# A change to a kernel

A Trainium2 kernel in Tile. Each change is traced through the code before it is run; then its result is given, and at the end why.

## The inputs

From the reference program:

~~~python
D_MODEL = 2048
BATCH = 1
SEQ = 512
DEPTH = 1
DEC_BATCH = 8
DEC_SEQ = 1
PAST_LEN = 2048
PAGE_SIZE = 128
N_META = 16
HG_WIDTH = D_MODEL // 2
AT_WIDTH = D_MODEL - HG_WIDTH
HG_DK = 128
HG_DV = 128
HG_HEADS = HG_WIDTH // HG_DV
HG_KW = HG_HEADS * HG_DK
AT_DQK = 64
AT_DV = 2 * AT_DQK
AT_HEADS = AT_WIDTH // AT_DV
AT_QKW = AT_HEADS * 2 * AT_DQK
N_BUCKETS = 32
MAX_DISTANCE = 128
MAX_EXACT = N_BUCKETS // 2
CHUNK = 64
Q_BLOCK = 128
RMS_EPS = 1e-6
NEG_INF = -1e30
PROJ_WIDTHS = [HG_KW, HG_KW, HG_WIDTH, HG_WIDTH, AT_QKW, AT_QKW, AT_WIDTH, AT_WIDTH]
D_IN = sum(PROJ_WIDTHS)
SPLIT_OFFSETS = [int(v) for v in np.cumsum(PROJ_WIDTHS)[:-1]]
kernel_name = "hymba_hgrn2_diffattn_decode_step"
_drawn_inputs = setup_inputs
def setup_inputs(seed: int = 0) -> dict:
    key = jax.random.key(seed)
    ks = jax.random.split(key, 16)
    n_pages = PAST_LEN // PAGE_SIZE
    n_phys = (5 * DEC_BATCH * n_pages + 3) // 4
    perm = jax.random.permutation(ks[5], n_phys)[:DEC_BATCH * n_pages]
    page_table = perm.reshape(DEC_BATCH, n_pages).astype(jnp.int32)
    f32 = jnp.float32
    return {
        "x_prompt": jax.random.normal(ks[0], (BATCH, SEQ, D_MODEL), f32),
        "x_sample": jax.random.normal(ks[1], (DEC_BATCH, DEC_SEQ, D_MODEL), f32),
        "cache_k": jax.random.normal(ks[2], (DEPTH, n_phys, PAGE_SIZE, AT_HEADS, 2 * AT_DQK), f32),
        "cache_v": jax.random.normal(ks[3], (DEPTH, n_phys, PAGE_SIZE, AT_HEADS, AT_DV), f32),
        "state_hgrn": 0.3 * jax.random.normal(ks[4], (DEPTH, DEC_BATCH, HG_HEADS, HG_DK, HG_DV), f32),
        "page_table": page_table,
        "meta_tokens": jax.random.normal(ks[6], (N_META, D_MODEL), f32),
        "rel_bias": 0.1 * jax.random.normal(ks[7], (N_BUCKETS, AT_HEADS), f32),
        "hgrn_lb": 0.1 * jax.random.normal(ks[8], (DEPTH + 1, HG_KW), f32),
        "norm_g": 1.0 + 0.02 * jax.random.normal(ks[9], (DEPTH, D_MODEL), f32),
        "w_in": jax.random.normal(ks[10], (DEPTH, D_MODEL, D_IN), f32) * D_MODEL ** -0.5,
        "hgrn_norm_g": 1.0 + 0.02 * jax.random.normal(ks[11], (DEPTH, HG_DV), f32),
        "diff_norm_g": 1.0 + 0.02 * jax.random.normal(ks[12], (DEPTH, AT_DV), f32),
        "diff_lambda": 0.1 * jax.random.normal(ks[13], (DEPTH, 4, AT_DQK), f32),
        "w_out": jax.random.normal(ks[14], (DEPTH, D_MODEL, D_MODEL), f32) * D_MODEL ** -0.5,
        "final_norm_g": 1.0 + 0.02 * jax.random.normal(ks[15], (D_MODEL,), f32),
    }
def setup_inputs(seed=0):
    import zlib
    import numpy as np
    out = dict(_drawn_inputs(seed))
    spreads = {}
    factors = {'rel_bias': 2.863,
     'hgrn_norm_g': 6.319,
     'diff_norm_g': 8.0,
     'diff_lambda': 8.0,
     'final_norm_g': 2.722}
    for name, (base, spread) in spreads.items():
        noise = np.random.default_rng([zlib.crc32(name.encode()), seed]).standard_normal(out[name].shape)
        drawn = base * np.exp(spread * noise) if base else spread * noise
        out[name] = __import__('jax').numpy.asarray(drawn.astype(out[name].dtype))
    for name, factor in factors.items():
        out[name] = (out[name] * factor).astype(out[name].dtype)
    return out
~~~

## The kernel

This version passes the check below. Parts that the changes do not touch are left out, as marked.

~~~python
import math
from contextlib import ExitStack
import numpy as np
import concourse.bass as bass
import concourse.tile as tile
from concourse import mybir
from concourse._compat import with_exitstack
F32 = mybir.dt.float32
F32R = mybir.dt.float32r
U32 = mybir.dt.uint32
I32 = mybir.dt.int32
AF = mybir.ActivationFunctionType
ALU = mybir.AluOpType
AX = mybir.AxisListType
P = 128
D = 2048
KC = D // P
SEQ = 512
NS = 8
NM = 16
CK = NM + SEQ + NS
CQ = SEQ + NS
S0 = SEQ
K0 = NM + SEQ
NKEY = NM + SEQ
H = 8
NPG = 16
NPHYS = 160
CHUNK = 64
EPS = 1e-6
NEG = -1e30
LAM_INIT = 0.8 - 0.6 * math.exp(-0.3 * 0)
W = 656
def rel_bucket(n):
    n = np.maximum(n, 0)
    nl = np.maximum(n, 16).astype(np.float32)
    large = 16 + (np.log(nl / np.float32(16)) / np.float32(math.log(128 / 16)) * np.float32(16)).astype(np.int32)
    return np.where(n < 16, n, np.minimum(large, 31))
def shape_constants():
    ident = np.eye(P, dtype=np.float32)
    t = np.arange(P)
    pair = ((t[:, None] // CHUNK == t[None, :] // CHUNK) & (t[:, None] <= t[None, :])).astype(np.float32)
# ... lines 43 to 45 left out
    scan[:, K0:] = 0.0
    cst = np.concatenate([ident, pair, scan], axis=1)
    x = np.arange(W)
    dist = 400 - np.where(x < 528, x, x - W)
# ... lines 50 to 56 left out
OF = W
NOH = W + 3 * P
class Counted:
    def __init__(self, eng, clock, name):
        self.eng, self.clock, self.name = eng, clock, name
# ... lines 62 to 80 left out
def ap_dtype(ap):
    return ap.dtype
@with_exitstack
def layer_kernel(ctx: ExitStack, tc: tile.TileContext, A):
    nc = tc.nc
    PSUM = bass.MemoryType.PSUM
    cp = ctx.enter_context(tc.tile_pool(name="const", bufs=1))
    big = ctx.enter_context(tc.tile_pool(name="big", bufs=1))
    wp = ctx.enter_context(tc.tile_pool(name="wp", bufs=2))
    mp = ctx.enter_context(tc.tile_pool(name="mp", bufs=1))
    sm = ctx.enter_context(tc.tile_pool(name="sm", bufs=2))
    psd = ctx.enter_context(tc.tile_pool(name="psd", bufs=3, space=PSUM))
    pst = ctx.enter_context(tc.tile_pool(name="pst", bufs=2, space=PSUM))
    pss = ctx.enter_context(tc.tile_pool(name="pss", bufs=2, space=PSUM))
    psv = ctx.enter_context(tc.tile_pool(name="psv", bufs=1, space=PSUM))
    dr = ctx.enter_context(tc.tile_pool(name="dr", bufs=1, space=bass.MemoryType.DRAM))
    clock = {"pe": 0.0, "dve": 0.0, "act": 0.0}
    V, G, T = Counted(nc.vector, clock, "dve"), nc.gpsimd, Counted(nc.tensor, clock, "pe")
    load, store = nc.sync.dma_start, nc.scalar.dma_start
    class Act(Counted):
        def __getattr__(self, op):
            return getattr(self.eng, op) if op == "preload_act_table_set" else Counted.__getattr__(self, op)
    S = Act(nc.scalar, clock, "act")
    EXPLN = "natural_log_exp_and_others"
    S.preload_act_table_set(EXPLN)
    def tp(name):
        return pst.tile([P, 512], F32, name=name, tag="tp")
    def sc(name):
        return pss.tile([P, 512], F32, name=name, tag="sc")
    pre = ctx.enter_context(ExitStack())
    hw = pre.enter_context(tc.tile_pool(name="pre", bufs=1))
    ident = cp.tile([P, P], F32, name="ident")
    load(out=ident, in_=A["cst"][:, 0:P])
    xn = [P, P, P, P, NM + NS]
    xs = [None] * 5
    def load_x(j):
        xs[j] = hw.tile([P, D], F32, name=f"x{j}", tag=f"L{j % 4}")
        load(out=xs[j], in_=A["x_prompt"][0, j * P:(j + 1) * P, :])
    grow = hw.tile([1, D], F32, name="grow", tag="grow")
    store(out=grow, in_=A["norm_g"])
    rowg = hw.tile([KC, P], F32, name="rowg", tag="rowg")
    store(out=rowg, in_=A["norm_g"][0].rearrange("(k p) -> k p", p=P))
    xs4 = hw.tile([NM + NS, D], F32, name="x4", tag="L3")
# ... lines 124 to 128 left out
    ones = cp.tile([P, P], F32, name="ones")
    G.memset(ones, 1.0)
    eps = cp.tile([P, 1], F32, name="eps")
    G.memset(eps, EPS)
    gB = hw.tile([P, D], F32, name="gB", tag="gB")
    warm = psv.tile([P, 512], F32, name="warm", tag="pv")
    def keep_warm(n):
        for _ in range(n):
            T.matmul(warm[:, :P], ones, ones, start=True, stop=True)
    GK = 4
    NPB = 6
    NG = KC // GK
    LEAD = 3
    def win(o):
        return A["w_in"][0, :, o * P:(o + 1) * P]
    HQ, HF, HI, HG, AQ, AK, AV, AG = (8 * i for i in range(8))
    blocks = []
    MID = NM + SEQ // 2
# ... lines 147 to 161 left out
    NIN = len(blocks)
    for n in range(KC):
        blocks.append((f"o{n}", A["w_out"][0, :, n * P:(n + 1) * P], ((0, 256), (256, CQ))))
    NB = len(blocks)
    raws, parts, psums = {}, {}, {}
    def load_raw(i):
        b, z = divmod(i, 2)
        if b < NB:
            raws[i] = wp.tile([P, KC // 2, P], F32, name="raw", tag="raw", bufs=3)
            load(out=raws[i], in_=blocks[b][1][z * D // 2:(z + 1) * D // 2, :].rearrange("(k p) n -> p k n", p=P))
    def split(u):
# ... lines 173 to 176 left out
        raw = raws[i][:, z * GK:(z + 1) * GK, :]
        hi = wp.tile([P, GK, P], F32R, name="hi", tag="hi", bufs=4)
        lo = wp.tile([P, GK, P], F32R, name="lo", tag="lo", bufs=4)
        S.copy(hi, raw)
        (V if lo_on_dve(b, g) else G).tensor_tensor(lo, raw, hi.bitcast(F32), op=ALU.subtract)
        parts[u] = (hi, lo)
        if z == NG // 2 - 1:
            load_raw(i + 3)
    def lo_on_dve(b, g):
        return b == 1 or (0 < b < 8 and g % 2 == 0) or (b >= NIN and g == 1)
    def group(u, mh, ml, only=None):
        b, g = divmod(u, NG)
        halves = blocks[b][2]
        if b not in psums:
            psums[b] = [psd.tile([P, c1 - c0], F32, name="ps", tag="ps") for c0, c1 in halves]
        hi, lo = parts[u] if only == 0 else parts.pop(u)
        for z, ((c0, c1), ps) in enumerate(zip(halves, psums[b])):
            if only not in (None, z):
                continue
            for kk in range(GK):
# ... lines 197 to 203 left out
    xh = [big.tile([P, GK, CK], F32R, name=f"xh{g}", tag=f"xh{g}") for g in range(NG)]
    xl = [big.tile([P, GK, CK], F32R, name=f"xl{g}", tag=f"xl{g}") for g in range(NG)]
    junk = mp.tile([P, D], mybir.dt.bfloat16, name="junk", tag="aq")
    turn = [0]
    stats = {}
    def norm_stat(j):
        n = xn[j]
        ss = stats[j] = sm.tile([P, 1], F32, name="ss", bufs=5)
        S.activation(junk[:n], xs[j][:n], AF.Square, accum_out=ss[:n])
        S.activation(ss[:n], ss[:n], AF.Ln, scale=1.0 / D, bias=eps[:n])
        S.activation(ss[:n], ss[:n], AF.Exp, scale=-0.5)
    def norm_scale(j, q):
        cs = slice(q * 512, (q + 1) * 512)
        V.scalar_tensor_tensor(xs[j][:, cs], xs[j][:, cs], stats[j], gB[:, cs], op0=ALU.mult, op1=ALU.mult)
    def to_columns(j, g):
        turn[0] += 1
        t = (tp if turn[0] % 2 else sc)("t_x")
        for kk in range(GK):
            T.transpose(t[:, kk * P:(kk + 1) * P], xs[j][:, (g * GK + kk) * P:(g * GK + kk + 1) * P], ident)
        t3 = t.rearrange("p (k c) -> p k c", c=P)
        cs = slice(NM + j * P, NM + (j + 1) * P)
        S.copy(xh[g][:, :, cs], t3)
        V.tensor_tensor(xl[g][:, :, cs], t3, xh[g][:, :, cs].bitcast(F32), op=ALU.subtract)
    load_x(2)
# ... lines 228 to 233 left out
    for q in range(4):
        t = (tp if q % 2 else sc)("t_g")
        T.matmul(t, ones[0:1, :], grow[:, q * 512:(q + 1) * 512], start=True, stop=True)
        gb.append(t)
    tg = psd.tile([P, 512], F32, name="t_gx", tag="ps")
    T.transpose(tg[:, 0:KC], rowg, ident[:KC, :KC])
    gx = hw.tile([P, KC], F32, name="gx", tag="gx")
    V.tensor_copy(gB[:, 0:512], gb[0])
    V.tensor_copy(gB[:, 512:1024], gb[1])
    V.tensor_scalar(xs4, xs4, stats[4][:NM + NS], None, op0=ALU.mult)
    t = psd.tile([P, 512], F32, name="t_xs", tag="ps")
    for k in range(KC):
        T.transpose(t[:, k * 24:k * 24 + 24], xs4[:, k * P:(k + 1) * P], ident[:24, :24])
    norm_stat(0)
    norm_stat(1)
# ... lines 249 to 253 left out
    x24 = hw.tile([P, KC, 24], F32, name="x24", tag="x24")
# ... lines 255 to 257 left out
    def small_columns(g):
        for c0, c1, s0, s1 in ((0, NM, 0, NM), (K0, CK, NM, NM + NS)):
            xv = x24[:, g * GK:(g + 1) * GK, s0:s1]
            G.tensor_copy(xh[g][:, :, c0:c1], xv)
            G.tensor_tensor(xl[g][:, :, c0:c1], xv, xh[g][:, :, c0:c1].bitcast(F32), op=ALU.subtract)
# ... lines 263 to 297 left out
    rows = hw.tile([18, P], F32, name="rows", tag="rows")
# ... lines 299 to 301 left out
    oh = hw.tile([33, NOH], F32, name="oh", tag="oh")
    store(out=oh, in_=A["oh"])
    relb = hw.tile([33, H], F32, name="relb", tag="relb")
    V.memset(relb[32:33, :], NEG)
    store(out=relb[0:32, :], in_=A["rel_bias"])
    dl = hw.tile([P, 256], F32, name="dl", tag="dl")
    store(out=dl, in_=A["diff_lambda"].rearrange("a b c -> a (b c)").to_broadcast([P, 256]))
    ptab = cp.tile([1, P], I32, name="ptab")
    store(out=ptab, in_=A["page_table"].rearrange("(o s) p -> o (s p)", o=1))
    cst = cp.tile([P, P + CK], F32, name="cst")
# ... lines 312 to 314 left out
    dp = hw.tile([P, 2, 64], F32, name="dp", tag="dp")
    dlv = dl.rearrange("p (a b c) -> p a b c", a=2, b=2)
    nlam = cp.tile([P, 1], F32, name="nlam")
    lb = cp.tile([P, H], F32, name="lb")
    lb1 = cp.tile([P, H], F32, name="lb1")
    bm = cp.tile([P, 3, H], F32, name="bm")
    bdec = cp.tile([P, NPG, 2 * H], F32, name="bdec")
    b_far, b_near, b_new = bm[:, 0, :], bm[:, 1, :], bm[:, 2, :]
    rowd = dr.tile([H, W], F32, name="rowd")
    skew = dr.tile([H, P * W], F32, name="skew")
    gat = cp.tile([P, 1], F32, name="gat")
    cols = cp.tile([P, 18], F32, name="cols")
    ghg = cols[:, 16:17]
    def small_constants():
        t = tp("t_rows")
        T.transpose(t[:, :18], rows, ident[:18, :18])
        V.tensor_copy(cols, t[:, :18])
        V.tensor_scalar(gat, cols[:, 17:18], 1.0 - LAM_INIT, None, op0=ALU.mult)
        V.tensor_tensor(dp, dlv[:, :, 0, :], dlv[:, :, 1, :], op=ALU.mult)
        dsum = sm.tile([P, 2], F32, name="dsum", bufs=1)
        V.tensor_reduce(dsum, dp, axis=AX.X, op=ALU.add)
        lbm = sm.tile([P, H], F32, name="lbm", bufs=1)
        lbe = sm.tile([P, 2, H], F32, name="lbe", bufs=1)
# ... lines 338 to 343 left out
        brow = hw.tile([H, W], F32, name="brow", tag="brow")
        for c0, c1 in ((0, 512), (512, W)):
            t = tp("t_br")
            T.matmul(t[:H, :c1 - c0], relb, oh[:, c0:c1], start=True, stop=True)
            V.tensor_scalar(brow[:, c0:c1], t[:H, :c1 - c0], -1.0, None, op0=ALU.mult)
        yield
        V.tensor_tensor(nlam, dsum[:, 1:2], dsum[:, 0:1], op=ALU.subtract)
        V.tensor_scalar(nlam, nlam, -LAM_INIT, None, op0=ALU.add)
        V.tensor_tensor(lbm, lbe[:, 0, :], lbe[:, 1, :], op=ALU.add)
        V.reciprocal(lbm, lbm)
        V.tensor_tensor(lb, lbe[:, 0, :], lbm, op=ALU.mult)
        V.tensor_scalar(lb1, lb, -1.0, 1.0, op0=ALU.mult, op1=ALU.add)
        yield
        store(out=rowd, in_=brow)
        t = tp("t_bm")
        for i in range(3):
            T.matmul(t[:, i * H:(i + 1) * H], oh[:, OF + i * P:OF + (i + 1) * P], relb, start=True, stop=True)
        V.tensor_copy(bm.rearrange("p m h -> p (m h)"), t[:, :3 * H])
        for c in range(2):
            bv = bdec.rearrange("p g (h c) -> p g h c", c=2)[:, :, :, c]
            V.tensor_copy(bv[:, 0:NPG - 1, :], b_far.unsqueeze(1).to_broadcast([P, NPG - 1, H]))
            V.tensor_copy(bv[:, NPG - 1, :], b_near)
        for h in range(H):
            yield
            store(out=skew[h].rearrange("(p w) -> p w", w=W), in_=rowd[h:h + 1, :].to_broadcast([P, W]))
        flag("const")
    for g in range(NG):
        group(g, xh, xl, 1)
        split(NG + g)
    aq = mp.tile([P, H, CQ], F32, name="aq")
    ak = [None] * H
    hgm = [None] * H
    akS = cp.tile([P, NS, H], F32, name="akS")
    avS = cp.tile([P, NS, H], F32, name="avS")
    oSa = cp.tile([P, NS, H], F32, name="oSa")
    oSh = cp.tile([P, H, NS], F32, name="oSh")
    wnew = cp.tile([P, NS, H], F32, name="wnew")
    snew = cp.tile([P, NS, H, 2], F32, name="snew")
    gSh = cp.tile([P, H, NS], F32, name="gSh")
    gSa = cp.tile([P, H, NS], F32, name="gSa")
    amask = [cp.tile([P, P], F32, name=f"am{i}") for i in range(2)]
    for a in amask:
        G.memset(a, 0.0)
    slot = [0]
    flags = {}
    threads = []
    pages = []
    def flag(name):
        flags[name] = slot[0]
    def spawn(gen, *after, first=False):
        threads.insert(0 if first else len(threads), [gen, list(after), 0])
    def step_threads():
        ran = False
        for th in list(threads):
            if th[2] > slot[0] or any(flags.get(f, slot[0]) >= slot[0] for f in th[1]):
                continue
            ran = True
            try:
                w = next(th[0])
                th[2] = slot[0] + (w if isinstance(w, int) else 1)
                th[1] = [] if w is None or isinstance(w, int) else [w] if isinstance(w, str) else list(w)
            except StopIteration:
                threads.remove(th)
        return ran
    UNIT, BEHIND = 0.6, 1.2
    def fill():
        while clock["dve"] + UNIT < clock["pe"] and page_step():
            pass
        clock["dve"] = max(clock["dve"], clock["pe"] - BEHIND)
    def later(slots, **k):
        def gen():
            yield slots
            store(**k)
        spawn(gen())
    qd = dr.tile([NS, H * P], F32, name="qd")
    hvd = [dr.tile([NS, P], F32, name=f"hvd{h}") for h in range(H)]
    ck = A["cache_k"][0].rearrange("g t h d -> g t (h d)")
    cv = A["cache_v"][0].rearrange("g t h d -> g t (h d)")
    scs, qbs, ws, accs = {}, {}, {}, {}
    AHEAD = NPB - 1
    steps = [("k", s, g) for s in range(2) for g in range(NPG)]
    for s in range(NS):
        ks = [("k", s + 2, g) for g in range(NPG)] if s + 2 < NS else []
        vs = [("v", s, g) for g in range(NPG)]
        steps += ks[:2]
        for i in range(NPG):
            steps += vs[i:i + 1] + ks[i + 2:i + 3]
    loaded = []
    done = [0]
    def load_pages(upto):
        while len(loaded) < min(upto, len(steps)):
            kind, s, g = steps[len(loaded)]
            i = s * NPG + g
            t = pg.tile([P, H * P], F32, name="pgt", tag="pg", bufs=NPB)
            r = nc.sync.value_load(ptab[0:1, i:i + 1], min_val=0, max_val=NPHYS - 1)
            load(out=t, in_=(ck if kind == "k" else cv)[bass.ds(r, 1), :, :].rearrange("o t c -> (o t) c"))
            loaded.append(t)
    half = [0]
    def load_q(s):
        if s < NS:
            qbs[s] = pg.tile([P, H * P], F32, name="qb", tag="qb")
            load(out=qbs[s], in_=qd[s:s + 1, :].to_broadcast([P, H * P]))
    def page_step():
        i = done[0]
        if i >= len(steps):
            return False
        kind, s, g = steps[i]
        z = half[0]
        if z == 0:
            if kind == "k" and (flags.get("q", slot[0]) >= slot[0] or g == 0 and s > 1 and f"w{s - 2}" not in flags):
                return False
            if kind == "v" and (f"w{s}" not in flags or g == 0 and s and flags.get(f"pv{s - 1}", slot[0]) >= slot[0]):
                return False
            load_pages(i + 1)
            if g == 0 and kind == "k":
                scs[s] = sm.tile([P, NPG + 1, 2 * H], F32, name="scd", bufs=2)
            elif g == 0:
                accs[s] = pg.tile([P, H, P], F32, name="acc", tag="acc")
        pt = loaded[i]
        if kind == "k":
            if z == 0:
                V.tensor_tensor(pt, pt, qbs[s], op=ALU.mult)
            else:
                V.tensor_reduce(scs[s][:, g, :], pt.rearrange("p (a d) -> p a d", d=64), axis=AX.X, op=ALU.add)
        else:
            acc, w = accs[s], ws[s]
            vt = pt.rearrange("p (h d) -> p h d", d=P)
            for h in range(z * H // 2, (z + 1) * H // 2):
                if g == 0:
                    V.tensor_scalar(acc[:, h, :], vt[:, h, :], w[:, g, h:h + 1], None, op0=ALU.mult)
                else:
                    V.scalar_tensor_tensor(acc[:, h, :], vt[:, h, :], w[:, g, h:h + 1], acc[:, h, :], op0=ALU.mult, op1=ALU.add)
        half[0] = 1 - z
        if z:
            if g == NPG - 1:
                if kind == "k":
                    load_q(s + 1)
                    spawn(softmax_dec(s), "snew")
                else:
                    spawn(pv_end(s))
            done[0] += 1
            load_pages(i + 1 + AHEAD)
        return True
    def softmax_dec(s):
        sco = scs[s]
        scp = sco[:, 0:NPG, :]
        V.tensor_tensor(scp, scp, bdec, op=ALU.add)
        V.tensor_copy(sco[:, NPG, :], snew[:, s].rearrange("p h c -> p (h c)"))
        mx = sm.tile([P, 2 * H], F32, name="mx", bufs=1)
        V.tensor_reduce(mx, sco.rearrange("p g a -> p a g"), axis=AX.X, op=ALU.max)
        yield
        t = tp("t_mx")
        T.transpose(t[:2 * H, :P], mx, ident)
        m16 = sm.tile([2 * H, 1], F32, name="m16", bufs=1)
        V.tensor_reduce(m16, t[:2 * H, :P], axis=AX.X, op=ALU.max)
        yield
        t2 = tp("t_mb")
        T.matmul(t2[:, :2 * H], m16.to_broadcast([2 * H, P]), ident[:2 * H, :2 * H], start=True, stop=True)
        V.tensor_tensor(sco, sco, t2[:, :2 * H].unsqueeze(1).to_broadcast([P, NPG + 1, 2 * H]), op=ALU.subtract)
        S.activation(sco, sco, AF.Exp)
        yield
        rs = sm.tile([P, 2 * H], F32, name="rs", bufs=1)
        V.tensor_reduce(rs, scp.rearrange("p g a -> p a g"), axis=AX.X, op=ALU.add)
        yield
        t3 = tp("t_sum")
        T.matmul(t3[:, :2 * H], ones, rs, start=True, stop=True)
        cf = sm.tile([P, 2 * H], F32, name="cf", bufs=1)
        V.tensor_tensor(cf, t3[:, :2 * H], sco[:, NPG, :], op=ALU.add)
        V.reciprocal(cf, cf)
        c1 = cf.rearrange("p (h c) -> p h c", c=2)[:, :, 1]
        V.tensor_scalar(c1, c1, nlam, None, op0=ALU.mult)
        V.tensor_tensor(sco, sco, cf.unsqueeze(1).to_broadcast([P, NPG + 1, 2 * H]), op=ALU.mult)
        w = sm.tile([P, NPG, H], F32, name="wd")
        scv = sco.rearrange("p g (h c) -> p g h c", c=2)
        V.tensor_tensor(w, scv[:, 0:NPG, :, 0], scv[:, 0:NPG, :, 1], op=ALU.add)
        V.tensor_tensor(wnew[:, s, :], scv[:, NPG, :, 0], scv[:, NPG, :, 1], op=ALU.add)
        ws[s] = w
        flag(f"w{s}")
    def pv_end(s):
        yield
        t = tp("t_o")
        for h in range(H):
            T.matmul(t[:, h:h + 1], accs[s][:, h, :], ones[:, 0:1], start=True, stop=True)
        S.copy(oSa[:, s, :], t[:, 0:H])
        flag(f"pv{s}")
    def decode_q():
        for b in range(2):
            qs = hw.tile([NS, 512], F32, name="qs", tag="t3", bufs=2)
            t = tp("t_q")
            for h in range(4):
                T.transpose(t[:NS, h * P:(h + 1) * P], aq[:, b * 4 + h, S0:S0 + NS], ident)
            S.activation(qs, t[:NS, :], AF.Copy, scale=-1.0)
            store(out=qd[:, b * 512:(b + 1) * 512], in_=qs)
        load_q(0)
        load_pages(AHEAD)
        flag("q")
        yield
    def decode_snew():
        pr = sm.tile([P, NS, H], F32, name="pr", bufs=1)
        V.tensor_tensor(pr, aq[:, :, S0:S0 + NS].rearrange("p h s -> p s h"), akS, op=ALU.mult)
        yield
        for c in range(2):
            cs = slice(c * 64, (c + 1) * 64)
            t = tp("t_sn")
            T.matmul(t[:, :NS * H], ones[cs, :], pr[cs].rearrange("p s h -> p (s h)"), start=True, stop=True)
            V.tensor_tensor(snew[:, :, :, c], b_new.unsqueeze(1).to_broadcast([P, NS, H]),
                            t[:, :NS * H].rearrange("p (s h) -> p s h", h=H), op=ALU.subtract)
        flag("snew")
        yield
    def to_tok(src, h, name, tag, dst, dst_s):
        t = tp("t_" + name)
        for j in range(4):
            T.transpose(t[:, j * P:(j + 1) * P], src[:, j * P:(j + 1) * P], ident)
        t2 = tp("t2_" + name)
        T.transpose(t2[:NM + NS, 0:P], src[:, SEQ:CK], ident)
        tok = hw.tile([P, 5, P], F32, name=name, tag=tag, bufs=2)
        S.copy(tok[:, 0:4, :].rearrange("p j d -> p (j d)"), t)
        S.copy(tok[:NM + NS, 4, :], t2[:NM + NS, 0:P])
        store(out=dst[0, 0, 0:SEQ, h, :].rearrange("(j p) d -> p j d", p=P), in_=tok[:, 0:4, :])
        store(out=dst[0, 0, SEQ:NKEY, h, :], in_=tok[0:NM, 4, :])
        store(out=dst_s[0, :, 0, h, :], in_=tok[NM:NM + NS, 4, :])
        return tok
    def k_out(h):
        to_tok(ak[h], h, "ktok", "t5", A["k_prompt"], A["k_sample"])
        yield
    def norm_chain(o, n, g, name, sq=None):
        if sq is None:
            sq = hw.tile([P, 512], F32, name="sq", tag="t6")[:, :n]
        S.activation(sq, o, AF.Square)
        yield
        t = tp("t_" + name)
        T.matmul(t[:, :n], ones, sq, start=True, stop=True)
        S.activation(sq, t[:, :n], AF.Ln, scale=1.0 / P, bias=eps)
        S.activation(sq, sq, AF.Exp, scale=-0.5)
        yield
        fill()
        V.scalar_tensor_tensor(o, o, g, sq, op0=ALU.mult, op1=ALU.mult)
    avs = {}
    def attn_head(h):
        av = avs[h]
        strip = hw.tile([P, 528], F32, name="strip", tag="t1", bufs=2)
        flat = skew[h]
        load(out=strip, in_=bass.AP(tensor=flat.tensor, offset=flat.offset, ap=[[W - 1, P], [1, 528]]))
        vtok = to_tok(av, h, "vtok", "t5", A["v_prompt"], A["v_sample"])
        G.tensor_copy(avS[:, :, h], av[:, K0:CK])
        heads[h] = dict(h=h, strip=strip, vtok=vtok, nm=sm.tile([P, 3, 4], F32, name="nm"),
                        s1=sm.tile([P, 4, 2], F32, name="s1"))
        flag(f"head{h}")
        yield
    heads = {}
    def attn():
        live = {}
        for n in range(4 * H + 4):
            h, j = divmod(n, 4)
            if n < 4 * H and j == 0:
                if f"head{h}" not in flags or flags[f"head{h}"] >= slot[0]:
                    yield f"head{h}"
                head = heads[h]
            i4, i3, i2, i1 = (live.get(n - d) for d in (4, 3, 2, 1))
            if i4:
                a, jj = i4["head"], i4["j"]
                o = psv.tile([P, 512], F32, name="o", tag="pv")
                for i in range(jj + 1):
                    T.matmul(o[:, :P], a["vtok"][:, i, :], i4["wT"][:, i * P:(i + 1) * P], start=i == 0, stop=False)
                T.matmul(o[:, :P], a["vtok"][0:NM, jj + 1, :], i4["wmT"], start=False, stop=True)
                S.copy(aq[:, a["h"], jj * P:(jj + 1) * P], o[:, :P])
                if jj == 3:
                    flag(f"attn{a['h']}")
                    spawn(norm_chain(aq[:, a["h"], 0:SEQ], SEQ, gat, "ra"), f"attn{a['h']}")
                del live[n - 4]
            if i3:
# ... lines 615 to 617 left out
                for i in range(jj + 1):
                    T.transpose(t[:, i * P:(i + 1) * P], i3["p"][0][:, i * P:(i + 1) * P], ident)
                t2, c2 = (t, L2) if jj < 3 else (tp("t_w2"), 0)
                T.transpose(t2[:NM, c2:c2 + P], i3["p"][0][:, L2:L2 + NM], ident)
                i3["wT"] = hw.tile([P, 512], F32, name="wT", tag="t4", bufs=2)
                S.copy(i3["wT"][:, :L2], t[:, :L2])
                i3["wmT"] = sm.tile([NM, P], F32, name="wmT")
                S.copy(i3["wmT"], t2[:NM, c2:c2 + P])
            if i1:
                a, L1 = i1["head"], (i1["j"] + 1) * P + NM
                for c in range(2):
                    S.activation(i1["p"][c][:, :L1], i1["p"][c][:, :L1], AF.Exp, bias=a["nm"][:, c, i1["j"]:i1["j"] + 1], scale=-1.0,
                                 accum_out=a["s1"][:, i1["j"], c:c + 1])
            if n < 4 * H:
                L = (j + 1) * P + NM
                it = dict(head=head, j=j, p=[], sc=[], se=[])
                live[n] = it
                for c in range(2):
                    cs = slice(c * 64, (c + 1) * 64)
                    s_ = sc("sc")
                    T.matmul(s_[:, :min(L, 512)], aq[cs, h, j * P:(j + 1) * P], ak[h][cs, 0:min(L, 512)], start=True, stop=True)
                    it["sc"].append(s_)
                    if L > 512:
                        e_ = tp("se")
                        T.matmul(e_[:, :NM], aq[cs, h, j * P:(j + 1) * P], ak[h][cs, 512:L], start=True, stop=True)
                        it["se"].append(e_)
            if i2:
                a, jj = i2["head"], i2["j"]
                L1 = (jj + 1) * P + NM
                p0, p1 = i2["p"]
                r = sm.tile([P, 2], F32, name="r")
                V.reciprocal(r, a["s1"][:, jj, :])
                V.tensor_scalar(r[:, 1:2], r[:, 1:2], nlam, None, op0=ALU.mult)
                S.activation(p1[:, :L1], p1[:, :L1], AF.Copy, scale=r[:, 1:2])
            fill()
            if i2:
                V.scalar_tensor_tensor(p0[:, :L1], p0[:, :L1], r[:, 0:1], p1[:, :L1], op0=ALU.mult, op1=ALU.add)
            if n < 4 * H:
                a = head
                x0 = 384 - j * P
                for c in range(2):
                    p = hw.tile([P, NKEY], F32, name=f"p{c}", tag=f"t{2 + c}", bufs=3 - c)
                    it["p"].append(p)
                    m = 3.0e38
                    if L > 512:
                        m = a["nm"][:, 2, c:c + 1]
                        V.tensor_tensor_reduce(p[:, 512:L], it["se"][c][:, :NM], a["strip"][:, x0 + 512:x0 + L], 1.0, 3.0e38,
                                               op0=ALU.add, op1=ALU.min, accum_out=m)
                    V.tensor_tensor_reduce(p[:, :min(L, 512)], it["sc"][c][:, :min(L, 512)], a["strip"][:, x0:x0 + min(L, 512)], 1.0, m,
                                           op0=ALU.add, op1=ALU.min, accum_out=a["nm"][:, c, j:j + 1])
            yield
    fts, hvs, qes, ebs = {}, {}, {}, {}
    def tl(n, tag, bufs):
        return hw.tile([P, CK], F32, name=n, tag=tag, bufs=bufs)
    def hgrn(h):
        f = fts[h]
        kx, b = tl("hk", "t1", 2), tl("hb", "t1", 2)
        S.activation(f, f, AF.Identity, scale=lb1[:, h:h + 1], bias=lb[:, h:h + 1])
        S.activation(kx, f, AF.Identity, scale=-1.0, bias=1.0)
        S.activation(f, f, AF.Ln)
        yield f"hgrn{h - 1}" if h else None
        V.tensor_tensor_scan(b, scanm, f, 0.0, op0=ALU.mult, op1=ALU.add)
        ke, kd, eb = f, tl("kd", "t2", 3), tl("eb", "t2", 3)
        ebs[h] = eb
        S.activation(eb, b, AF.Exp)
        S.activation(ke[:, 0:K0], b[:, 0:K0], AF.Exp, scale=-1.0)
        bl = b[:, NM + CHUNK - 1:K0:CHUNK]
        G.tensor_tensor(kd[:, NM:K0].rearrange("p (c t) -> p c t", t=CHUNK), bl.unsqueeze(2).to_broadcast([P, 8, CHUNK]),
                        b[:, NM:K0].rearrange("p (c t) -> p c t", t=CHUNK), op=ALU.subtract)
        G.tensor_tensor(kd[:, 0:NM], b[:, NM - 1:NM].to_broadcast([P, NM]), b[:, 0:NM], op=ALU.subtract)
        yield
        S.activation(kd[:, 0:K0], kd[:, 0:K0], AF.Exp)
        G.tensor_tensor(ke[:, NM:K0], ke[:, NM:K0], kx[:, NM:K0], op=ALU.mult)
        yield
        G.tensor_tensor(kd[:, 0:K0], kd[:, 0:K0], kx[:, 0:K0], op=ALU.mult)
        yield f"hi{h}"
        v = hvs[h]
        t = sc("t_hv")
        T.transpose(t[:NS, 0:P], v[:, K0:CK], ident)
        T.transpose(t[:NM, P:2 * P], v[:, 0:NM], ident)
        T.transpose(t[:NM, 2 * P:3 * P], kd[:, 0:NM], ident)
        vt = tp("t_hvt")
        for j in range(4):
            T.transpose(vt[:, j * P:(j + 1) * P], v[:, NM + j * P:NM + (j + 1) * P], ident)
        hv8 = sm.tile([NS, P], F32, name="hv8", bufs=1)
        S.copy(hv8, t[:NS, 0:P])
        store(out=hvd[h], in_=hv8)
        vkm = sm.tile([NM, 2, P], F32, name="vkm", bufs=1)
        S.copy(vkm.rearrange("p a d -> p (a d)"), t[:NM, P:3 * P])
        vtok = hw.tile([P, 4, P], F32, name="hvtok", tag="t5", bufs=2)
        S.copy(vtok.rearrange("p j d -> p (j d)"), vt)
        yield
        sd = pg.tile([P, NS, P], F32, name="sd", tag="pg", bufs=NPB)
        load(out=sd, in_=A["state_hgrn"][0, :, h].rearrange("s k v -> k s v"))
        vb = pg.tile([P, NS, P], F32, name="vb", tag="pg", bufs=NPB)
        load(out=vb, in_=hvd[h].rearrange("(o s) d -> o s d", o=1).to_broadcast([P, NS, P]))
        kt = tp("t_hkt")
        for j in range(4):
            T.transpose(kt[:, j * P:(j + 1) * P], kd[:, NM + j * P:NM + (j + 1) * P], ident)
        t = sc("t_s0")
        T.matmul(t[:, 0:P], vkm[:, 1, :], vkm[:, 0, :], start=True, stop=True)
        ktok = hw.tile([P, 4, P], F32, name="hktok", tag="t4", bufs=2)
        S.copy(ktok.rearrange("p j d -> p (j d)"), kt)
        st = sm.tile([P, P], F32, name="st", tag="st", bufs=5)
        S.copy(st, t[:, 0:P])
        yield f"hq{h}"
        qe = qes[h]
        o = mp.tile([P, CQ], F32, name="hgm", tag=f"ak{h}")
        hgm[h] = o
        eS = eb[:, K0:CK].unsqueeze(2).to_broadcast([P, NS, P])
        kS = kx[:, K0:CK].unsqueeze(2).to_broadcast([P, NS, P])
        prev = None
        for j in range(5):
            if prev:
                am, s0, s1, jj = prev
                op = psv.tile([P, 512], F32, name="ho", tag="pv")
                T.matmul(op[:, :P], vtok[:, jj, :], am, start=True, stop=False)
                q0 = jj * P
                T.matmul(op[:, 0:CHUNK], s0, qe[:, q0:q0 + CHUNK], start=False, stop=False)
                T.matmul(op[:, CHUNK:P], s1, qe[:, q0 + CHUNK:q0 + P], start=False, stop=True)
            if j < 4:
                ks, cs = slice(NM + j * P, NM + (j + 1) * P), slice(j * P, (j + 1) * P)
                ap, u0, u1 = sc("at"), sc("up"), tp("up")
                T.matmul(ap[:, :P], ke[:, ks], qe[:, cs], start=True, stop=True)
                T.matmul(u0[:, :P], ktok[0:CHUNK, j, :], vtok[0:CHUNK, j, :], start=True, stop=True)
                T.matmul(u1[:, :P], ktok[CHUNK:P, j, :], vtok[CHUNK:P, j, :], start=True, stop=True)
            if prev:
                S.copy(o[:, jj * P:(jj + 1) * P], op[:, :P])
            prev = None
            if j < 4:
                am = amask[j % 2]
                V.copy_predicated(am, pairm, ap[:, :P])
                q0 = NM + j * P
                s0 = st
                s1 = sm.tile([P, P], F32, name="st", tag="st", bufs=5)
                V.scalar_tensor_tensor(s1, s0, eb[:, q0 + CHUNK - 1:q0 + CHUNK], u0[:, :P], op0=ALU.mult, op1=ALU.add)
                st = sm.tile([P, P], F32, name="st", tag="st", bufs=5)
                V.scalar_tensor_tensor(st, s1, eb[:, q0 + P - 1:q0 + P], u1[:, :P], op0=ALU.mult, op1=ALU.add)
                prev = (am, s0, s1, j)
            if j == 0:
                G.tensor_tensor(vb, vb, kS, op=ALU.mult)
                G.tensor_tensor(sd, sd, eS, op=ALU.mult)
            if j == 2:
                G.tensor_tensor(sd, sd, vb, op=ALU.add)
            if j == 4:
                later(2, out=A["s_prompt"][0, 0, h], in_=st)
                later(2, out=A["s_sample"][0, :, h].rearrange("s k v -> k s v"), in_=sd)
                t = tp("t_os")
                for s in range(NS):
                    T.matmul(t[:, s:s + 1], sd[:, s, :], qe[:, S0 + s:S0 + s + 1], start=True, stop=True)
                S.copy(oSh[:, h, :], t[:, 0:NS])
            yield
        flag(f"hgrn{h}")
        yield from norm_chain(o[:, 0:SEQ], SEQ, ghg, "rh")
        flag(f"hnorm{h}")
    def evac(ps, dst, name):
        for (c0, c1), p in zip(blocks[bidx[name]][2], ps):
            o_ = 0 if dst.free_size() == CK else NM
            S.activation(dst[:, c0 - o_:c1 - o_], p, AF.Copy, scale=-0.125 if name[:2] == "aq" else 1.0)
    bidx = {b[0]: i for i, b in enumerate(blocks)}
    def block_done(name, ps):
        kind, h = name[:2], int(name[2:]) if name[0] != "o" else 0
        flag(name)
        if kind == "aq":
            evac(ps, aq[:, h, :], name)
            if h == H - 1:
                spawn(decode_q(), name)
        elif kind == "ak":
            ak[h] = mp.tile([P, CK], F32, name=f"ak{h}", tag=f"ak{h}")
            evac(ps, ak[h], name)
            G.tensor_copy(akS[:, :, h], ak[h][:, K0:CK])
            spawn(k_out(h), name)
            if h == H - 1:
                spawn(decode_snew(), name)
        elif kind == "av":
            avs[h] = hw.tile([P, CK], F32, name="av", tag="t0", bufs=1)
            evac(ps, avs[h], name)
            spawn(attn_head(h), name, first=True)
            if h == 0:
                spawn(attn())
        elif kind == "hf":
            f = fts[h] = tl("hf", "t0", 1)
            for (c0, c1), p in zip(hk_, ps):
                S.activation(f[:, c0:c1], p, AF.Sigmoid)
            S.preload_act_table_set(EXPLN)
            spawn(hgrn(h), name, f"attn{h}")
        elif kind == "hi":
            hvs[h] = tl("hv", "t3", 2)
            evac(ps, hvs[h], name)
        elif kind == "hq":
            qe = qes[h] = hw.tile([P, CQ], F32, name="qe", tag="t3", bufs=2)
# ... lines 809 to 813 left out
        elif kind in ("hg", "ag"):
            g = hw.tile([P, CQ], F32, name="gate", tag="t3", bufs=2)
            for (c0, c1), p in zip(hq_, ps):
                S.activation(g[:, c0 - NM:c1 - NM], p, AF.Silu)
            mix, gs = (hgm[h], gSh) if kind == "hg" else (aq[:, h, :], gSa)
            if name == blocks[NIN - 1][0]:
                for _ in gate(g, mix, gs[:, h, :], True):
# ... lines 821 to 826 left out
    def gate(g, mix, gs, last=False):
        e = V if last else G
        e.tensor_tensor(mix[:, 0:SEQ], mix[:, 0:SEQ], g[:, 0:SEQ], op=ALU.mult)
        e.tensor_copy(gs, g[:, S0:CQ])
        yield
    mh, ml = [None] * NG, [None] * NG
    def mixed(k):
        return hgm[k] if k < H else aq[:, k - H, :]
    def mix_split(k, c0, c1):
        g, kk = divmod(k, GK)
        if mh[g] is None:
            mh[g] = big.tile([P, GK, CQ], F32R, name=f"mh{g}", tag=f"xh{g}")
            ml[g] = big.tile([P, GK, CQ], F32R, name=f"ml{g}", tag=f"xl{g}")
        hi, lo = mh[g][:, kk, c0:c1], ml[g][:, kk, c0:c1]
        S.copy(hi, mixed(k)[:, c0:c1])
        V.tensor_tensor(lo, mixed(k)[:, c0:c1], hi.bitcast(F32), op=ALU.subtract)
    def decode_norm(k0):
        o, g, gs = (oSh.rearrange("p h s -> p (h s)"), ghg, gSh) if k0 == 0 else (oSa.rearrange("p s h -> p (s h)"), gat, gSa)
        if k0:
            V.tensor_tensor(wnew, wnew, avS, op=ALU.mult)
            V.tensor_tensor(oSa, oSa, wnew, op=ALU.add)
        sq = sm.tile([P, NS * H], F32, name="sqs", bufs=1)
        yield from norm_chain(o, NS * H, g, "rs", sq)
        flag(f"dnorm{k0}")
    def decode_mix(k0):
        gs, ov = (gSh, oSh) if k0 == 0 else (gSa, oSa.rearrange("p s h -> p h s"))
        V.tensor_tensor(gs, gs, ov, op=ALU.mult)
        for g in range(2):
            gg = k0 // GK + g
            gv = gs[:, g * GK:(g + 1) * GK, :]
            V.tensor_copy(mh[gg][:, :, S0:CQ], gv)
            V.tensor_tensor(ml[gg][:, :, S0:CQ], gv, mh[gg][:, :, S0:CQ].bitcast(F32), op=ALU.subtract)
    NQ = 4
    QW = D // NQ
    xr, xsm, stat = {}, {}, {}
    def out_load(q):
        xr[q] = hw.tile([P, 4, QW], F32, name=f"xr{q}", tag=f"xr{q}")
        load(out=xr[q], in_=A["x_prompt"][0, :, q * QW:(q + 1) * QW].rearrange("(j p) d -> p j d", p=P))
        xsm[q] = hw.tile([NS, QW], F32, name=f"xsm{q}", tag=f"xsm{q}")
        load(out=xsm[q], in_=A["x_sample"][:, 0, q * QW:(q + 1) * QW])
    def out_block(n, ps):
        y = hw.tile([P, CQ], F32, name="y", tag="y", bufs=2)
        S.copy(y[:, 0:256], ps[0])
        S.copy(y[:, 256:CQ], ps[1])
        spawn(out_tok(n, y), f"o{n}")
    def squares(q, j0, j1, s):
        junk = sc("junk")
        for j in range(j0, j1):
            S.activation(junk[:, :QW], xr[q][:, j, :], AF.Square, accum_out=stat[0][:, j, q:q + 1])
        if s:
            S.activation(junk[:NS, :QW], xsm[q], AF.Square, accum_out=stat[0][:NS, 4, q:q + 1])
    def add_res(n, y, j0, j1, s):
        q, c = divmod(n, KC // NQ)
        cs = slice(c * P, (c + 1) * P)
        t = tp("t_y")
        for j in range(j0, j1):
            T.transpose(t[:, j * P:(j + 1) * P], y[:, j * P:(j + 1) * P], ident)
        xc = xr[q][:, j0:j1, cs]
        V.tensor_tensor(xc, xc, t[:, j0 * P:j1 * P].rearrange("p (j d) -> p j d", d=P), op=ALU.add)
        if s:
            t = tp("t_ys")
            T.transpose(t[:NS, :P], y[:, S0:CQ], ident)
            V.tensor_tensor(xsm[q][:, cs], xsm[q][:, cs], t[:NS, :P], op=ALU.add)
    def out_tok(n, y):
        q, c = divmod(n, KC // NQ)
        add_res(n, y, 0, 4, True)
        if c == KC // NQ - 1:
            yield
            squares(q, 0, 4, True)
            yield
            gq = gfin[:, q * QW:(q + 1) * QW]
            G.tensor_tensor(xr[q], xr[q], gq.unsqueeze(1).to_broadcast([P, 4, QW]), op=ALU.mult)
            G.tensor_tensor(xsm[q], xsm[q], gq[:NS], op=ALU.mult)
        yield
    def out_last(z, ps):
        n, ql = KC - 1, NQ - 1
        j0, j1 = 2 * z, 2 * z + 2
        if z == 0:
            stat["y"] = hw.tile([P, CQ], F32, name="y", tag="y", bufs=2)
            stat["r"] = sm.tile([P, 5], F32, name="rfin", bufs=1)
            V.memset(stat["r"], 1.0)
        y, r = stat["y"], stat["r"]
        S.copy(y[:, z * 256:256 if z == 0 else CQ], ps)
        add_res(n, y, j0, j1, z)
        squares(ql, j0, j1, z)
# ... lines 912 to 939 left out
    for u in range(NG, (NB - 1) * NG):
        slot[0] += 1
        b, g = divmod(u, NG)
        if b == 5 and g == 0:
            assert "const" in flags
            pre.close()
            mid = ctx.enter_context(ExitStack())
            pg = mid.enter_context(tc.tile_pool(name="pg", bufs=1))
            hw = mid.enter_context(tc.tile_pool(name="hw", bufs=1))
        if b == NIN and g == 0:
            while any(f"hnorm{h}" not in flags for h in range(H)) or any(f"dnorm{k0}" not in flags for k0 in (0, H)):
                step_threads()
                page_step()
                slot[0] += 1
            decode_mix(0)
            decode_mix(H)
            mid.close()
            hw = ctx.enter_context(tc.tile_pool(name="epi", bufs=1))
            gfin = hw.tile([P, D], F32, name="gfin")
            store(out=gfin, in_=A["final_norm_g"].rearrange("(o d) -> o d", o=1).to_broadcast([P, D]))
            stat[0] = sm.tile([P, 5, NQ], F32, name="stat", bufs=1)
            out_load(0)
        if b > NIN and b % 4 == 3 and g == 0 and (b - NIN) // 4 + 1 < NQ:
            out_load((b - NIN) // 4 + 1)
        split(u + LEAD)
        group(u, *((xh, xl) if b < NIN else (mh, ml)))
        if b == NIN - 1 and g > 0:
            for k in range((g - 1) * GK, g * GK):
                mix_split(k, 0, SEQ)
# ... lines 969 to 975 left out
    while threads:
        slot[0] += 1
        step_threads()
    b = NB - 1
    for z in range(2):
        for g in range(NG):
            group(b * NG + g, mh, ml, z)
            if z == 0 and g == 0:
                split(b * NG + 3)
        out_last(z, psums[b][z])
    last = {}
    for ins in list(nc.cur_bb.bb.instructions):
        e = ins.engine
        if e in last:
            tc.add_manual_dep(ins, last[e].name, mybir.DependencyInfo(mybir.DependencyClass.NoSync, mybir.DependencyReason.DATA),
                              reason="order of issue")
        last[e] = ins
_INS = ["x_prompt", "x_sample", "cache_k", "cache_v", "state_hgrn", "page_table", "meta_tokens", "rel_bias",
        "hgrn_lb", "norm_g", "w_in", "hgrn_norm_g", "diff_norm_g", "diff_lambda", "w_out", "final_norm_g"]
_OUTS = [("y_prompt", (1, SEQ, D)), ("y_sample", (NS, 1, D)), ("k_prompt", (1, 1, NM + SEQ, H, P)),
         ("v_prompt", (1, 1, NM + SEQ, H, P)), ("s_prompt", (1, 1, H, P, P)), ("k_sample", (1, NS, 1, H, P)),
         ("v_sample", (1, NS, 1, H, P)), ("s_sample", (1, NS, H, P, P))]
def kernel(**inputs):
# ... lines 999 to 1004 left out
    for n, a in given.items():
        arrays[f"in_{n}"] = a
        aps[n] = nc.dram_tensor(f"in_{n}", a.shape, mybir.dt.from_np(a.dtype), kind="ExternalInput").ap()
    for n, shape in _OUTS:
        aps[n] = nc.dram_tensor(f"out_{n}", shape, F32, kind="ExternalOutput").ap()
# ... lines 1010 to 1014 left out
~~~

## The check

Each version is built for the chip and then run in the instruction-level simulator with its race detector on. The run must end, and the outputs must be finite and agree with the reference within bounds. A version can fail by a data race, a semaphore race, a deadlock, NaN or inf, wrong values, a read of memory that it has not written, or a refusal by the build. The simulator fills memory that was never written with NaN and refuses most reads of bytes that still belong to an earlier tile. Tile gives a tile its slot at its first write; tiles of one tag take their slots in the order in which the code first writes them, while other ready work may be reordered; a deadlock over slots is found when the kernel is built.

## Change 1, to the kernel above

~~~diff
--- before.py
+++ after.py
@@ -421,9 +421,10 @@
     cv = A["cache_v"][0].rearrange("g t h d -> g t (h d)")
     scs, qbs, ws, accs = {}, {}, {}, {}
     AHEAD = NPB - 1
-    steps = [("k", s, g) for s in range(2) for g in range(NPG)]
+    KA = 3
+    steps = [("k", s, g) for s in range(KA) for g in range(NPG)]
     for s in range(NS):
-        ks = [("k", s + 2, g) for g in range(NPG)] if s + 2 < NS else []
+        ks = [("k", s + KA, g) for g in range(NPG)] if s + KA < NS else []
         vs = [("v", s, g) for g in range(NPG)]
         steps += ks[:2]
         for i in range(NPG):
@@ -450,13 +451,13 @@
         kind, s, g = steps[i]
         z = half[0]
         if z == 0:
-            if kind == "k" and (flags.get("q", slot[0]) >= slot[0] or g == 0 and s > 1 and f"w{s - 2}" not in flags):
+            if kind == "k" and (flags.get("q", slot[0]) >= slot[0] or g == 0 and s >= KA and f"w{s - KA}" not in flags):
                 return False
             if kind == "v" and (f"w{s}" not in flags or g == 0 and s and flags.get(f"pv{s - 1}", slot[0]) >= slot[0]):
                 return False
             load_pages(i + 1)
             if g == 0 and kind == "k":
-                scs[s] = sm.tile([P, NPG + 1, 2 * H], F32, name="scd", bufs=2)
+                scs[s] = sm.tile([P, NPG + 1, 2 * H], F32, name="scd", bufs=KA)
             elif g == 0:
                 accs[s] = pg.tile([P, H, P], F32, name="acc", tag="acc")
         pt = loaded[i]
@@ -513,7 +514,7 @@
         c1 = cf.rearrange("p (h c) -> p h c", c=2)[:, :, 1]
         V.tensor_scalar(c1, c1, nlam, None, op0=ALU.mult)
         V.tensor_tensor(sco, sco, cf.unsqueeze(1).to_broadcast([P, NPG + 1, 2 * H]), op=ALU.mult)
-        w = sm.tile([P, NPG, H], F32, name="wd")
+        w = sm.tile([P, NPG, H], F32, name="wd", bufs=KA)
         scv = sco.rearrange("p g (h c) -> p g h c", c=2)
         V.tensor_tensor(w, scv[:, 0:NPG, :, 0], scv[:, 0:NPG, :, 1], op=ALU.add)
         V.tensor_tensor(wnew[:, s, :], scv[:, NPG, :, 0], scv[:, NPG, :, 1], op=ALU.add)
@@ -695,7 +696,6 @@
         t = sc("t_hv")
         T.transpose(t[:NS, 0:P], v[:, K0:CK], ident)
         T.transpose(t[:NM, P:2 * P], v[:, 0:NM], ident)
-        T.transpose(t[:NM, 2 * P:3 * P], kd[:, 0:NM], ident)
         vt = tp("t_hvt")
         for j in range(4):
             T.transpose(vt[:, j * P:(j + 1) * P], v[:, NM + j * P:NM + (j + 1) * P], ident)
@@ -703,7 +703,7 @@
         S.copy(hv8, t[:NS, 0:P])
         store(out=hvd[h], in_=hv8)
         vkm = sm.tile([NM, 2, P], F32, name="vkm", bufs=1)
-        S.copy(vkm.rearrange("p a d -> p (a d)"), t[:NM, P:3 * P])
+        S.copy(vkm[:, 0, :], t[:NM, P:2 * P])
         vtok = hw.tile([P, 4, P], F32, name="hvtok", tag="t5", bufs=2)
         S.copy(vtok.rearrange("p j d -> p (j d)"), vt)
         yield
@@ -714,10 +714,14 @@
         kt = tp("t_hkt")
         for j in range(4):
             T.transpose(kt[:, j * P:(j + 1) * P], kd[:, NM + j * P:NM + (j + 1) * P], ident)
+        t = sc("t_km")
+        T.transpose(t[:NM, 0:P], kd[:, 0:NM], ident)
+        S.copy(vkm[:, 1, :], t[:NM, 0:P])
+        ktok = hw.tile([P, 4, P], F32, name="hktok", tag="t4", bufs=2)
+        S.copy(ktok.rearrange("p j d -> p (j d)"), kt)
+        yield
         t = sc("t_s0")
         T.matmul(t[:, 0:P], vkm[:, 1, :], vkm[:, 0, :], start=True, stop=True)
-        ktok = hw.tile([P, 4, P], F32, name="hktok", tag="t4", bufs=2)
-        S.copy(ktok.rearrange("p j d -> p (j d)"), kt)
         st = sm.tile([P, P], F32, name="st", tag="st", bufs=5)
         S.copy(st, t[:, 0:P])
         yield f"hq{h}"
~~~

### Trace

1. The hunks in order.
 - `KA = 3`; `steps` starts with K pages of samples 0..2 and then pairs V of s with K of s+3.
 - The gate in `page_step` becomes `s >= KA` and `w{s - KA}`. Tag `scd` in pool `sm` goes from 2 to 3 slots of [128,17,16] fp32.
 - `wd` goes from the pool's 2 to 3 slots of [128,16,8] fp32.
 - In `hgrn`, the transpose of `kd[:, 0:NM]` leaves `t_hv`, and the copy into `vkm` shrinks to half 0.
 - In the next stage a new `sc("t_km")` takes that transpose, and `S.copy` fills `vkm[:, 1, :]`. The `ktok` copy moves up, and a new `yield` stands before `t_s0`.

2. Step list by hand. The first loop gives 48 K entries. For s=0, `ks` is K3: K3[0], K3[1], V0[0], K3[2], V0[1], ..., V0[13], K3[15], V0[14], V0[15]. For s=4, `ks` is K7. For s=5..7, `s + KA < NS` is false, so only V entries follow. K samples 0..7 and V samples 0..7 appear once each, 256 entries. The page index `s * NPG + g` ends at 127, inside `ptab`. `loaded[i]` and `steps[i]` still march together.

3. `scd` slots. Samples 0,1,2 take slots 0,1,2 and sample 3 takes slot 0. Does `scs[3]` get a first write while `scs[0]` still has a reader to be traced? K3[0] returns False unless `w0` is in `flags`, and `flag(f"w{s}")` is the last act of `softmax_dec(0)`, after `wnew[:, s, :]` reads `scv`. V steps read `ws[s]`, not `scs`. The middle trip (K5 needs w2) and the last (K7 needs w4) are the same. Closed by `f"w{s - KA}" not in flags`.

4. Can the gates starve each other? K3[0] needs w0; w0 needs `softmax_dec(0)`, spawned at K0[15] and waiting on `snew`, which `decode_snew` flags after ak7 without any page. V0[0] needs w0. V1[0] needs pv0, from `pv_end(0)`, spawned at V0[15]. No gate waits on a later entry.

5. `wd` slots. `ws[3]` takes the slot of `ws[0]`. `softmax_dec(3)` is spawned at K3[15], with V0[14] and V0[15] untraced: four half steps that read `ws[0]`. The first write of `w` sits behind four yields, hence at least five slots after the spawn. If fewer than four halves fell in those slots, the vector queue would hold `w3`'s write ahead of its slot's last readers. The old list had K2[15] followed by the same two V entries with 2 slots, so the distance is unchanged. A slot has 12 matmuls of up to 272 columns for each half of the block. At one column per 2.4 GHz cycle that is near 2.7 µs, against about 1.2 µs per half page, so five slots hold about ten halves. The margin is comfortable, though it is a count and not a guard.

6. Single-slot tags `mx`, `m16`, `rs`, `cf`. How many `softmax_dec` threads can start in one slot? K pages start at `q` (after aq7); the threads wait on `snew` (after ak7). Formerly at most samples 0 and 1 could pile up; now sample 2 can too.

7. Two together: slot N traces mx0, mx1. Slot N+1 traces transpose mx0 into tp slot a, m16_0, transpose mx1 into b, m16_1. m16_1 needs m16_0 released by the `t_mb` matmul of N+2, which takes tp slot a, freed by the m16_0 reduce. That runs if no other tp tile comes between.

8. Three together: t_mx0 in a, t_mx1 in b, t_mx2 in a. Then `t_mb` of sample 0 needs b, whose reader is the m16_1 reduce. That reduce waits for the m16_0 slot, released only by that same `t_mb` matmul. This is a real cycle, a deadlock at build, provided all three threads start in the same slot.

9. Is that met? It needs 96 halves between `q` and `snew`. The block order is in the left-out lines 147 to 161. `lo_on_dve` loads the vector engine for b < 8, which suits aq as blocks 0..7. If ak follows as blocks 8..15, the window is 32 slots. With 2.7 µs each plus the transposes of `k_out`, about 95 µs, it holds 80 to 84 halves. K0 and K1 (64) finish, K2 (96) does not. Sample 2's thread would then start some slots after N.

10. Does a staggered third thread hurt? With a start at N+1, mx2 comes after transpose mx1 is traced. m16_2 is traced at N+2 after the `t_mb` of samples 0 and 1, since threads run in list order. `rs` and `cf` have their readers traced before the third thread's writes in the same way. K2 page steps now mix with the softmax stages on the vector queue, but each depends only on its page load and `qbs[2]`. `load_q(2)` is called at K1[15], before K2[0]. `qb` has one slot, and K1's readers are all traced by then. The cycle of step 8 stays tied to a same-slot start.

11. `vkm`. Half 0 is written from `t[:NM, P:2 * P]`, which the second transpose wrote, all 16 rows and 128 columns. Half 1 is written from `t_km[:NM, 0:P]`, just transposed. The `t_s0` matmul reads both, after both copies. The shape [16,128] fits `kd[:, 0:NM]` transposed through `ident`. The first copy no longer touches columns 2P:3P, so nothing unwritten is read. `kd` was completed in the `kx` multiply, stages earlier.

12. PSUM in `hgrn`. `sc` has two slots; `t_hv`, `t_km` and `t_s0` are each read by ScalarE copies traced before their slot is wanted again. ScalarE reads PSUM legally, and the copy goes into fp32 SBUF.

13. The added yield. If the thread already waits for `hi{h}` when hi is flagged at slot X, stages run at X+1, X+2 and X+3, then wait for `hq{h}`. If hq is the block after hi, its flag is at X+4 and the next stage at X+5, as before. So in that case the extra slot is absorbed and the tags t0, t1, t2 and t3 keep their release points. `yield f"hgrn{h-1}"` orders `vkm`'s single slot between heads. If hq came first, one slot of slippage could matter to the single t0 slot; the order is not printed.

14. Space. `scd` adds 1088 bytes and `wd` 512 per partition, a small growth whose total cannot be formed.

15. Weighing. Every printed access has a writer. The one real hazard is step 8's deadlock, met only if K2 ends before `snew`; the estimate in step 9 puts it short. The riskiest new access is the reuse of `scd` by sample 3, closed by the `w{s - KA}` gate. The forecast is a pass, with a deadlock as the main alternative.

Verdict before the run: it passes the check (chance of passing: 66 in 100).

### Result

The version passed the check.

## Why change 1 passed

A near version deadlocked:

~~~text
DeadlockException: Deadlock detected!
Tile raw_4112 (needed by I-4113, InstDMACopy from kernel.py::171) is waiting for a slot of tag 'raw' (without tag= or offset=, a tile's tag is its name) of pool 'wp' (bufs=3); all of that tag's slots are held by raw_3561, raw_3736, raw_3912.
Tile wd_4047 (needed by I-4048, InstTensorTensor from kernel.py::65) is waiting for a slot of tag 'wd' (without tag= or offset=, a tile's tag is its name) of pool 'sm' (bufs=2); all of that tag's slots are held by wd_3459, wd_3469.
If the tiles on a line above must be live at the same time, raise bufs= for their tag or give some of them another tag.
  line 1014, in kernel: with tile.TileContext(nc) as tc:
~~~

From that version to this one:

~~~diff
--- before.py
+++ after.py
@@ -515,5 +515,5 @@
         V.tensor_scalar(c1, c1, nlam, None, op0=ALU.mult)
         V.tensor_tensor(sco, sco, cf.unsqueeze(1).to_broadcast([P, NPG + 1, 2 * H]), op=ALU.mult)
-        w = sm.tile([P, NPG, H], F32, name="wd")
+        w = sm.tile([P, NPG, H], F32, name="wd", bufs=KA)
         scv = sco.rearrange("p g (h c) -> p g h c", c=2)
         V.tensor_tensor(w, scv[:, 0:NPG, :, 0], scv[:, 0:NPG, :, 1], op=ALU.add)
~~~

The place most likely to break is the life of `w`. `ws[s]` is read from V page 0 to V page 15 of sample s. With `KA = 3` the list after K2[15] is K3[0], K3[1], V0[0], and so on to V0[15]: 32 entries, 64 half steps. `softmax_dec(2)` writes its `w` behind only four yields, so `w2` is traced while most readers of `w0` are still untraced. `w0`, `w1` and `w2` are live together, and `bufs=KA` gives each a slot.

The near version left `wd` at the pool's two. Its message has `wd_4047` waiting on `wd_3459` and `wd_3469`, likely `w2` against `w0` and `w1`. The rule comes from the code and the message: the end of `layer_kernel` chains each engine's instructions in "order of issue", so V steps traced after `w2` cannot run ahead of it to free `w0`. The wait on `raw_4112` likely follows: pages start only after aq7, when `lo_on_dve` is false until `NIN`, so `raw` is not read on the vector queue there, but its `hi` copies sit on the ScalarE queue, chained behind work that waits for vector results.

With three slots, `w3` replaces `w0`. After K3[15] only V0[14] and V0[15] remain, four half steps. The original list has the same distance with two slots, K2[15] before those two V pages. `scd` is held separately by `f"w{s - KA}" not in flags`.

On a chip. No chip run of this version is shown, and a pass in the simulator leaves that open.

The trace in hindsight. The forecast was right. Step 5 decided it: it took the `wd` reuse, found the four remaining half steps and compared them with the four yields. It never asked why two slots would fail, which is the 64 half steps between K2[15] and the end of V0. Step 5's ten halves are an estimate for the main loop; the loop before `decode_mix(0)` calls `page_step()` explicitly once per slot, so the estimate does not cover it. Step 9 rested on the left-out block order and a guessed rate. The pass settles that step 8's cycle is not met in this build; a same-slot start of three threads was not run. Step 15 ranked `scd` riskiest, but the near run points to `wd`.

To carry over. When a software pipeline is deepened by one sample in a kernel that chains each engine's instructions in order of issue, count for each tile passed between stages how many are live before the last reader of the oldest is traced, and check that its tag has that many slots; here, raising only the first stage's tag is not enough.
